# A change to a kernel

A Trainium2 kernel in raw Bass. Each change is traced through the code before it is run; then its result is given, and at the end why.

## The inputs

From the reference program:

~~~python
D_MODEL = 1024
BATCH = 1
SEQ = 512
DEPTH = 2
GRID_W = 64
CTX_LEN = 256
EPS = 1e-6
NEG_INF = -1e30
MIX_WIDTH = D_MODEL
A_GROUPS = 4
A_CHUNK = 128
A_WIDTH = MIX_WIDTH // 2
A_GDIM = A_WIDTH // A_GROUPS
B_HEADS = 8
B_WIDTH = MIX_WIDTH - A_WIDTH
B_HDIM = B_WIDTH // B_HEADS
NA_ROWS = 8
NA_COLS = 16
NA_QCB = NA_COLS
NA_KCB = 2 * NA_COLS
C_HEADS = 16
C_KV_HEADS = 4
C_HDIM = D_MODEL // C_HEADS
C_QBLOCK = 128
ROPE_THETA = 10000.0
D_FF = 2816
CONV_W = 3
N_EVEN = (DEPTH + 1) // 2
N_ODD = DEPTH // 2
IN_AB = 2 * A_WIDTH + 3 * B_WIDTH
IN_C = (C_HEADS + 2 * C_KV_HEADS) * C_HDIM
HEAD_DIM = 64
MLA_HEADS = 6
MLA_NOPE = 64
MLA_ROPE = 32
MLA_V = 64
MLA_QK = MLA_NOPE + MLA_ROPE
Q_LORA = 256
KV_LORA = 128
SWA_HEADS = 6
SWA_KV_HEADS = 2
SWA_GROUP = SWA_HEADS // SWA_KV_HEADS
WINDOW = 128
SB_HEADS = 4
BLOCK = 128
NUM_BUCKETS = 32
MAX_DISTANCE = 128
MLA_WIDTH = MLA_HEADS * MLA_V
SWA_WIDTH = SWA_HEADS * HEAD_DIM
SB_WIDTH = SB_HEADS * HEAD_DIM
def setup_inputs(seed=0):
    out = dict(first_inputs(seed))
    for name, value in second_inputs(seed + 1).items():
        if name != "x":
            out[name + "_2"] = value
    return out
def setup_inputs(seed=0):
    import zlib
    import numpy as np
    out = dict(_drawn_inputs(seed))
    spreads = {}
    factors = {'a_b_s': 2.946,
     'a_v_g': 5.291,
     'b_rpb': 5.953,
     'c_q_g': 8.0,
     'c_k_g': 8.0,
     'conv_b': 5.393,
     'q_a_norm_2': 8.0,
     'mla_q_norm_2': 8.0,
     'mla_k_norm_2': 8.0,
     'swa_q_norm_2': 7.894,
     'swa_k_norm_2': 8.0,
     'sinks_2': 200.0,
     'rel_bias_2': 2.862}
    for name, (base, spread) in spreads.items():
        noise = np.random.default_rng([zlib.crc32(name.encode()), seed]).standard_normal(out[name].shape)
        drawn = base * np.exp(spread * noise) if base else spread * noise
        out[name] = __import__('jax').numpy.asarray(drawn.astype(out[name].dtype))
    for name, factor in factors.items():
        out[name] = (out[name] * factor).astype(out[name].dtype)
    return out
~~~

## The kernel

This version passes the check below. Parts that the changes do not touch are left out, as marked.

~~~python
from contextlib import ExitStack
import numpy as np
import concourse.bass as bass
from concourse import mybir
F32 = mybir.dt.float32
F32R = mybir.dt.float32r
I32 = mybir.dt.int32
ALU = mybir.AluOpType
ACT = mybir.ActivationFunctionType
AX_X = mybir.AxisListType.X
P = 128
D = 1024
KT = D // P
TX = 512
TC = 256
T0 = TX + TC
# ... lines 17 to 19 left out
BANK = 512
CH = 1024
RAW = 6
# ... lines 23 to 29 stand in the diff
THETA = 10000.0
QC = [8 * b + i + 4 * j for b in range(2) for i in range(4) for j in range(2)]
# ... lines 32 to 38 stand in the diff
    NCOL += _k
def parts(T):
# ... lines 41 to 47 stand in the diff
        self.K, self.sem = K, K.sem
        self.base, self.c_next = dict(K.total), len(K.chunks)
        counts = self.counts()
        self.ring_before, K.ring_now = K.ring_now, None
# ... lines 52 to 56 left out
    def counts(self):
        return {}
    def at(self, name, n=0):
        return self.base.get(name, 0) + n
    def ring(self, T):
        return 3 if T == T0 else 6
    def ring_counts(self, T, n):
        self.ring_T = T
        R = self.ring(T)
        c = {f"out_free{s}": len(range(s, n, R)) for s in range(R)}
        c["out_ready"] = n
        return c
    def slot(self, T, i, n=None):
        w = 1024 if T == T0 else 512
        s = i % self.ring(T)
        return self.K.pf[:, s * w:s * w + (T if n is None else n)]
# ... lines 73 to 94 left out
    def ahead(self, sp):
        for c in range(RAW):
            load_chunk(self.K, sp, self.c_next + c)
    def sp(self, e): pass
    def pe(self, e): pass
    def act(self, e): pass
    def dve(self, e): pass
# ... lines 102 to 104 left out
def up_chunk(K, w, col, used, n=P):
# ... lines 106 to 108 left out
def load_chunk(K, sp, c, n=0, src=None):
    if c < K.loaded or c >= len(K.chunks):
        return
    K.loaded = c + 1
    own, a, b, _ = K.chunks[c]
    src = own if src is None else src
    if c >= RAW:
        sp.wait_ge(K.sem["w_lo"], c - RAW + 1 + n * LC)
    dst = K.raw[:, c % RAW, 0:a * b].rearrange("p (a b) -> p a b", a=a)
    sp.dma_start(dst, src).then_inc(K.sem[f"raw_in{c % RAW}"], 16)
def split_hi(K, act, c, n=0):
# ... lines 120 to 123 left out
    if c >= HL:
        act.wait_ge(K.sem["out_ready"], K.chunks[c - HL][3] + n * LT)
    act.activation(K.whi[:, c % HL, 0:a * b], K.raw[:, c % RAW, 0:a * b], ACT.Copy).then_inc(K.sem["w_hi"], 1)
def split_lo(K, pool, c, n=0):
# ... lines 128 to 130 left out
    pool.wait_ge(K.sem["w_hi"], c + 1 + n * LC)
    pool.tensor_tensor(K.wlo[:, c % HL, 0:a * b], K.raw[:, c % RAW, 0:a * b],
                       K.whi[:, c % HL, 0:a * b].bitcast(F32), ALU.subtract).then_inc(K.sem["w_lo"], 1)
def chunk_ops(K, pe, c, n=0):
    pe.wait_ge(K.sem["w_lo"], c + 1 + n * LC)
    _, a, b, _ = K.chunks[c]
    return [w[:, c % HL, 0:a * b].rearrange("p (a b) -> p a b", a=a) for w in (K.whi, K.wlo)]
def three(pe, out, lhs, rhs, first, last):
    (lh, ll), (rh, rl) = lhs, rhs
    pe.matmul(out, lh, rh, start=first, stop=False)
    pe.matmul(out, lh, rl, start=False, stop=False)
# ... lines 142 to 175 stand in the diff
        K = self.K
        self.settled(e)
        e.wait_ge(K.sem["rows_in"], self.at("rows_in", 16 * len(self.vectors)))
        for v in range(len(self.vectors)):
            e.activation(self.row(v), K.ada_acc[:, v, :], ACT.Silu).then_inc(self.sem["silu_ready"], 1)
# ... lines 181 to 208 stand in the diff
        self.K, self.tasks, self.t0, self.rows = K, tasks, K.ada_tasks, K.rows
# ... lines 210 to 224 stand in the diff
                     K.w_ada_rows[bass.ds((8 * t + q) * P + n * (16 * P), P), :]).then_inc(there, 16)
    def acc(self, dve, i, q, n=0):
        K, t = self.K, self.t0 + i
# ... lines 228 to 230 left out
        if c > 0:
            dve.wait_ge(K.sem["ada_used"], c + n * 16)
        if q == 0 and t > 0:
            dve.wait_ge(K.sem["ada_read"], t + n * 2)
        last = len(self.tasks[i]) - 1
        for v in range(last + 1):
            ins = dve.tensor_tensor_reduce(out=chunk if v == last else K.ada_acc[:, 0, :], in0=chunk, in1=self.rows.row(v),
                                           scale=1.0, scalar=0.0, op0=ALU.mult, op1=ALU.add,
                                           accum_out=K.ada_sum[:, 8 * v + q:8 * v + q + 1])
        ins.then_inc(K.sem["ada_used"], 1)
# ... lines 241 to 265 stand in the diff
    e.wait_ge(ph.free(T, i), ph.is_read(T, i))
    e.scalar_tensor_tensor(out=tmp, in0=tmp, scalar=-0.5 / n, in1=r, op0=ALU.mult, op1=ALU.mult).then_inc(K.sem["dve_step"], 1)
    e.wait_ge(K.sem["dve_step"], K.step())
    e.scalar_tensor_tensor(out=r, in0=tmp, scalar=1.5, in1=r, op0=ALU.add, op1=ALU.mult).then_inc(K.sem["dve_step"], 1)
    e.wait_ge(K.sem["dve_step"], K.step())
class Modulated(Phase):
# ... lines 272 to 275 left out
    def gains(self, e, s):
        K = self.K
        g, _, scale = self.pre[s]
        e.scalar_tensor_tensor(
            out=K.coef[:, 16 * s + 8:16 * s + 16], in0=K.mod[:, scale:scale + 8],
            scalar=1.0, in1=K.cols[:, g:g + 8], op0=ALU.add, op1=ALU.mult).then_inc(K.sem["dve_step"], 1)
        e.wait_ge(K.sem["dve_step"], K.step())
    def high(self, e):
        K = self.K
        for k in range(8):
            e.wait_ge(self.sem["xm_full"], self.at("xm_full", k + 1))
            for s, (a, w) in enumerate(parts(self.T)):
                shift = self.pre[s][1] + k
                ins = e.activation(K.xhi[:, k, a:a + w], self.product(k)[:, a:a + w], ACT.Identity,
                                   bias=K.mod[:, shift:shift + 1])
            ins.then_inc(self.sem["xm_hi"], 1)
    def low(self, e):
        K, T = self.K, self.T
# ... lines 294 to 312 left out
class Norm(Modulated):
    def __init__(self, K, T, post, pre):
        self.T, self.post, self.pre = T, post, pre
        self.norm_y = post is not None and post[0][0] is not None
        self.sums = self.norm_y + (pre is not None)
        super().__init__(K)
        self.y_read = K.y_read if post is not None else None
    def counts(self):
        c = self.ring_counts(self.T, self.sums)
        c.update(sq_ready=8 * self.sums, sq_used=7 * self.sums, r0_ready=self.sums)
# ... lines 323 to 327 left out
    def h_there(self, act, k):
        if self.post is not None:
            act.wait_ge(self.sem["h_ready"], self.at("h_ready", k + 1))
    def squares(self, act, n, src, ready):
        K, T = self.K, self.T
# ... lines 333 to 337 left out
        act.wait_ge(self.sem["out_ready"], self.at("out_ready", n + 1))
        act.activation(K.rstd[:, 0:T], self.slot(T, n), ACT.Abs_reciprocal_sqrt, bias=K.eps[:, 0:1]).then_inc(self.sem["r0_ready"], 1)
    def act(self, e):
        K, T = self.K, self.T
        if self.norm_y:
            self.squares(e, 0, K.y, self.y_read)
        if self.pre is not None:
            self.squares(e, self.sums - 1, K.h, self.h_there)
            self.high(e)
    def pe(self, e):
        K, T = self.K, self.T
# ... lines 349 to 356 left out
    def rsqrt(self, e, n):
        e.wait_ge(self.sem["r0_ready"], self.at("r0_ready", n + 1))
        newton(self, e, self.slot(self.T, n), self.K.rstd[:, 0:self.T], self.K.t2[:, 1, 0:self.T], self.T, n)
    def dve(self, e):
        K, T = self.K, self.T
# ... lines 362 to 369 left out
                ins.then_inc(K.sem["dve_step"], 1)
                e.wait_ge(K.sem["dve_step"], K.step())
# ... lines 372 to 380 left out
                    e.tensor_tensor(K.t2[:, k % 2, 0:T], src, K.rstd[:, 0:T], ALU.mult).then_inc(K.sem["dve_step"], 1)
                    e.wait_ge(K.sem["dve_step"], K.step())
# ... lines 383 to 388 left out
        if self.pre is not None:
            if self.post is not None:
# ... lines 391 to 396 stand in the diff
        super().__init__(K)
        self.h_done, self.ada_read, self.summed = K.h_done, K.ada_tasks, 0
        self.split_after, self.done = [], 0
        K.phases[-2].norm = self
    def counts(self):
        return dict(sq_ready=8, sq_used=8, r0_ready=1, xm_full=8, xm_hi=8, x_ready=8)
# ... lines 403 to 407 left out
    def sum(self, e, k):
        if k < 0:
            return
        if k == 0:
            e.wait_ge(self.sem["ada_read"], self.ada_read)
# ... lines 413 to 416 left out
    def pe(self, e):
        for k in range(self.summed, 8):
            self.sum(e, k)
    def squared(self, e, k):
        K = self.K
# ... lines 422 to 432 left out
        K = self.K
# ... lines 434 to 441 left out
        K = self.K
# ... lines 443 to 445 left out
        e.scalar_tensor_tensor(out=tmp, in0=self.total(), scalar=EPS, in1=r, op0=ALU.add, op1=ALU.mult).then_inc(K.sem["dve_step"], 1)
        e.wait_ge(K.sem["dve_step"], K.step())
        e.scalar_tensor_tensor(out=tmp, in0=tmp, scalar=-0.5, in1=r, op0=ALU.mult, op1=ALU.mult).then_inc(K.sem["dve_step"], 1)
        e.wait_ge(K.sem["dve_step"], K.step())
        e.scalar_tensor_tensor(out=r, in0=tmp, scalar=1.5, in1=r, op0=ALU.add, op1=ALU.mult).then_inc(K.sem["dve_step"], 1)
        e.wait_ge(K.sem["dve_step"], K.step())
        self.low(e)
class Gate:
    def __init__(self, gate, factor):
        self.gate, self.factor = gate, factor
    def begin(self, K, e):
        e.tensor_scalar(K.coef[:, 0:8], K.mod[:, self.gate:self.gate + 8], self.factor, None,
                        ALU.mult).then_inc(K.sem["dve_step"], 1)
        e.wait_ge(K.sem["dve_step"], K.step())
# ... lines 460 to 462 left out
class Proj(Phase):
    def __init__(self, K, T, w, jobs, x_wait=None, tasks=(), gate=None):
        self.T, self.x_wait, self.gate, self.norm = T, x_wait, gate, None
        self.half = T // P // 2
        self.products = []
        c = len(K.chunks)
        for job in jobs:
            col, n, tok, _ = job
            own = tuple(range(c, c + (n // P if n > P else 1)))
# ... lines 472 to 474 left out
        self.ada = Ada(K, list(tasks))
        self.c0 = len(K.chunks)
        for i, ((col, n, tok, _), t, own) in enumerate(self.products):
            if t:
                continue
            cols = list(range(col, col + n, P))
# ... lines 481 to 485 left out
    def counts(self):
        return self.ring_counts(self.T, len(self.products))
# ... lines 488 to 490 left out
    def sp(self, e):
        self.ahead(e)
        for i in range(self.n):
            load_chunk(self.K, e, self.c0 + i + HL)
            for g, q in self.rows_at(i):
                self.ada.load(e, g, q)
    def two(self, w, own, k):
        s = [c % HL for c in own]
        if len(s) == 1:
# ... lines 500 to 505 stand in the diff
        for i in range(pair):
            self.take(e, T, i)
        ws = [chunk_ops(K, e, own[0]) for _, _, own in self.products[:pair]]
        for k in range(8) if pair else ():
            self.x_wait(e, k)
            for i, (wh, wl) in enumerate(ws):
                n = self.products[i][0][1]
                for a, w in parts(T):
                    ins = three(e, self.slot(T, i)[0:n, a:a + w], (wh[:, k, :], wl[:, k, :]),
# ... lines 515 to 522 stand in the diff
                    if i == 0 and self.x_wait:
                        self.x_wait(e, k)
                    for a, w in parts(T):
                        ins = three(e, self.slot(T, i)[0:n, a:a + w], (wh[:, k, :], wl[:, k, :]),
# ... lines 527 to 536 stand in the diff
                                    (self.two(K.whi, own, k), self.two(K.wlo, own, k)), k == 0, k == 7)
            ins.then_inc(self.sem["out_ready"], 1)
            if self.norm:
                self.norm.sum(e, i - 3)
    def act(self, e):
        T = self.T
        for i, ((_, n, _, read), tok, own) in enumerate(self.products):
            if tok is None:
# ... lines 545 to 551 left out
                e.wait_ge(self.sem["out_ready"], self.at("out_ready", i + 1))
                read(e, self.slot(T, i)).then_inc(self.free(T, i), 1)
            else:
                e.wait_ge(self.sem["out_ready"], self.at("out_ready", i + 1))
# ... lines 556 to 568 left out
                e.wait_ge(self.sem["out_ready"], self.at("out_ready", m + 1))
# ... lines 570 to 573 left out
class Ffn(Phase):
    def __init__(self, K, T, w_up, w_down, a_col, g_col, conv, tasks, gate=None):
        self.gate, self.norm = gate, None
        self.T, self.w_up, self.w_down, self.a_col, self.g_col, self.conv = T, w_up, w_down, a_col, g_col, conv
        super().__init__(K)
        self.ada = Ada(K, tasks)
# ... lines 580 to 589 left out
        K.y_read = K.h_done = lambda e, k: e.wait_ge(self.free(T, self.down_tile(GRP, k)), self.is_read(T, self.down_tile(GRP, k)))
    def counts(self):
        c = self.ring_counts(self.T, 12 * GRP)
        c.update(tap=4 * GRP if self.conv is not None else 0, gate=2 * GRP, prod=2 * GRP, act_hi=2 * GRP,
                 act_lo=2 * GRP)
        return c
# ... lines 596 to 612 left out
    def run(self, e, body, mod=False):
# ... lines 614 to 633 left out
        K = self.K
# ... lines 635 to 666 left out
        K, T = self.K, self.T
# ... lines 668 to 681 left out
                                ins.then_inc(self.sem["out_ready"], 1)
# ... lines 683 to 690 left out
                    ins.then_inc(self.sem["out_ready"], 1)
# ... lines 692 to 703 left out
                    ins.then_inc(self.sem["out_ready"], 1)
# ... lines 705 to 708 left out
        K, T = self.K, self.T
# ... lines 710 to 714 left out
                    e.wait_ge(self.sem["out_ready"], self.at("out_ready", t + 1 + n * LT))
# ... lines 716 to 729 left out
                    e.wait_ge(self.sem["out_ready"], self.at("out_ready", self.down_tile(j - 1, 7) + 1 + n * LT))
# ... lines 731 to 739 left out
        K, T = self.K, self.T
# ... lines 741 to 769 left out
                e.wait_ge(self.sem["out_ready"], self.at("out_ready", t + 1 + n * LT))
# ... lines 771 to 789 left out
        ins.then_inc(self.K.sem["dve_step"], 1)
        e.wait_ge(self.K.sem["dve_step"], self.steps0 + 4 * j + q + 1 + n * 8)
    def pool(self, e):
        K, T = self.K, self.T
        def body(e, j, n):
# ... lines 795 to 803 left out
            if j > 0:
# ... lines 805 to 815 stand in the diff
        nt = T0 // P
        for t in range(nt):
            ins = e.bn_stats(K.bst[:, t * 6:t * 6 + 6], K.vtok[:, t, :])
        ins.then_inc(K.sem["dve_step"], 1)
        e.wait_ge(K.sem["dve_step"], K.step())
        for t in range(nt):
            ins = e.bn_aggr(K.bag[:, t, :], K.bst[:, t * 6:t * 6 + 6])
        ins.then_inc(self.sem["var_ready"], 1)
        e.wait_ge(self.sem["std_ready"], self.at("std_ready", 1))
        e.reciprocal(K.bag[:, :, 1], K.bag[:, :, 1]).then_inc(K.sem["dve_step"], 1)
        e.wait_ge(K.sem["dve_step"], K.step())
        for t in range(nt):
# ... lines 828 to 833 stand in the diff
            bs = K.b_s[:, g * P:(g + 1) * P].unsqueeze(1).to_broadcast([P, nt, P])
            ins = e.scalar_tensor_tensor(out=K.sT[:, g, :].rearrange("p (n i) -> p n i", n=nt), in0=src,
# ... lines 836 to 848 stand in the diff
                ins = e.matmul(self.slot(T0, g)[:, t * P:(t + 1) * P], K.vtok[:, t, g * P:(g + 1) * P],
                               K.w_s[:, g * P:(g + 1) * P], start=True, stop=True)
            ins.then_inc(self.sem["out_ready"], 1)
class Split(Phase):
    def __init__(self, K, srcs, T, ready, first=0):
        self.srcs, self.T, self.first, self.ready = srcs, T, first, ready
        super().__init__(K)
    def counts(self):
        return {"mix_hi": len(self.srcs), "mix_lo": len(self.srcs)}
    def act(self, e):
        K, T = self.K, self.T
        self.drained(e)
        e.wait_ge(self.sem[self.ready], self.at(self.ready))
        for i, src in enumerate(self.srcs):
            e.activation(K.xhi[:, self.first + i, 0:T], src, ACT.Copy).then_inc(self.sem["mix_hi"], 1)
    def pool(self, e):
        K, T = self.K, self.T
        for i, src in enumerate(self.srcs):
# ... lines 867 to 870 left out
    def __init__(self, heads, tiles, out, half=0, biased=False, diag=False, sinks=None):
        self.heads, self.tiles, self.out, self.half = heads, tiles, out, half
        self.biased, self.diag, self.sinks = biased, diag, sinks
class Bias:
    def __init__(self, n, raws, load, prepare, tile, free):
        self.n, self.raws, self.load, self.prepare, self.tile, self.free = n, raws, load, prepare, tile, free
class Attn(Phase):
    def __init__(self, K, groups, bias=None):
        self.groups, self.bias, self.pt_all = groups, bias, K.pt
# ... lines 880 to 887 left out
        self.ada_read = K.ada_tasks
# ... lines 889 to 931 left out
        K, bias = self.K, self.bias
# ... lines 933 to 935 left out
        e.wait_ge(K.sem["ada_read"], self.ada_read)
        e.wait_ge(self.sem["rpb_in"], self.at("rpb_in"))
# ... lines 938 to 947 left out
        bias = self.bias
# ... lines 949 to 957 left out
        K, n = self.K, len(self.steps)
# ... lines 959 to 1055 left out
        K, n = self.K, len(self.steps)
# ... lines 1057 to 1069 left out
                    e.tensor_reduce(m, x[:, w:], AX_X, ALU.max).then_inc(K.sem["dve_step"], 1)
                    e.wait_ge(K.sem["dve_step"], K.step())
                e.tensor_tensor_reduce(out=x[:, 0:w], in0=x[:, 0:w], in1=bias, scale=1.0, scalar=first, op0=ALU.add,
                                       op1=ALU.max, accum_out=m).then_inc(K.sem["dve_step"], 1)
                e.wait_ge(K.sem["dve_step"], K.step())
# ... lines 1075 to 1078 left out
                e.tensor_tensor(d, d, K.causal[:, :], ALU.add).then_inc(K.sem["dve_step"], 1)
                e.wait_ge(K.sem["dve_step"], K.step())
# ... lines 1081 to 1085 left out
                e.tensor_tensor(total, total, self.stat(3, s, j), ALU.add).then_inc(K.sem["dve_step"], 1)
                e.wait_ge(K.sem["dve_step"], K.step())
# ... lines 1088 to 1120 left out
    def counts(self):
        c = self.ring_counts(self.T, len(self.order))
        n = len(self.tiles)
        c.update(sq_ready=n, r0_ready=n, qn_ready=n, qc_ready=sum(t["rope"] is not None for t in self.tiles))
        return c
    def sp(self, e):
        for i in range(len(self.chunks)):
            load_chunk(self.K, e, self.c0 + i)
# ... lines 1129 to 1237 left out
    def __init__(self, K, groups):
        self.groups = groups
        super().__init__(K)
    def counts(self):
        c = self.ring_counts(TX, len(self.groups))
        c.update(sq_ready=sum(len(g[0]) for g in self.groups), sq_used=sum(len(g[0]) - 1 for g in self.groups),
                 r0_ready=len(self.groups), gn_ready=len(self.groups))
        return c
# ... lines 1246 to 1282 left out
    def __init__(self, K):
        self.pos, self.rtmp = K.pos_i, K.rtmp
        super().__init__(K)
    def counts(self):
        return {"ang_ready": 2, "cs_ready": 2}
# ... lines 1288 to 1323 left out
    def act(self, e):
        K = self.K
        e.wait_ge(self.sem["ang_ready"], self.at("ang_ready", 2))
        for t in (K.cosT, K.sinT):
            e.activation(t, t, ACT.Sin).then_inc(self.sem["cs_ready"], 1)
class BiasTable(Phase):
    def __init__(self, K, heads, tables):
        self.pos, self.heads, self.tables = K.pos_i, heads, tables
        super().__init__(K)
    def counts(self):
        return {"bias_ready": 1}
# ... lines 1335 to 1381 left out
    def __init__(self, K, heads, tables):
        self.heads, self.tables = heads, tables
        super().__init__(K)
    def counts(self):
        return {"bias_kept": 16 * len(self.heads)}
# ... lines 1387 to 1393 left out
class Stick(Phase):
    WIDTH = [(4 - kt) * P for kt in range(4)]
    PLACE = [0, 512, 896, 1152]
    def __init__(self, K, heads):
        self.heads, self.pairs = heads, len(heads) // 2
        super().__init__(K)
    def counts(self):
        n, np_ = 8 * self.pairs, self.pairs
        return dict(z_ready=n, st_abs=2 * n, st_e=n, st_nl=n, a_ready=n, lg_ready=n, st_exp=n,
                    so_ready=np_, st_done=np_)
# ... lines 1404 to 1416 left out
    def sp(self, e):
        self.ahead(e)
# ... lines 1419 to 1424 stand in the diff
                e.wait_ge(self.sem["st_nl"], self.at("st_nl", 2 * i - 2))
# ... lines 1426 to 1517 left out
class MlaValues(Phase):
    def __init__(self, K, uq, ukv):
        self.uq, self.ukv = uq, ukv
        super().__init__(K)
    def counts(self):
        return dict(self.ring_counts(TX, 4), mw_in=32)
    def sp(self, e):
        K = self.K
        self.ahead(e)
        e.wait_ge(self.sem["st_done"], self.at("st_done"))
        e.dma_start(K.wuq, self.uq.rearrange("(k p) n -> p k n", p=P)).then_inc(K.sem["mw_in"], 16)
        e.dma_start(K.wukv, self.ukv).then_inc(K.sem["mw_in"], 16)
    def pe(self, e):
# ... lines 1531 to 1533 left out
        for t in range(4):
# ... lines 1535 to 1537 left out
            e.matmul(out, K.ckv[:, 0, t * P:(t + 1) * P], rhs, start=True, stop=True).then_inc(self.sem["out_ready"], 1)
    def act(self, e):
        K = self.K
        for t in range(4):
            e.wait_ge(self.sem["out_ready"], self.at("out_ready", t + 1))
# ... lines 1543 to 1549 stand in the diff
        + [f"raw_in{i}" for i in range(RAW)] + [f"out_free{i}" for i in range(6)]
        + [f"first_rows{i}" for i in range(FIRST)]
# ... lines 1552 to 1554 left out
def tokens_to(dst, col, func=ACT.Copy):
    return lambda e, src, t: e.activation(dst[:, t:t + src.shape[1], col:col + src.shape[2]], src, func)
class Keep:
    def step(self):
        self.steps += 1
        return self.steps
def build(nc, io, out, stop=None):
# ... lines 1562 to 1568 stand in the diff
            return to.enter_context(nc.sbuf_tensor("s_" + name, shape, dt))
        K.sem = {n: ctx.enter_context(nc.semaphore(n)) for n in SEMS}
# ... lines 1571 to 1603 left out
        with ExitStack() as ffn:
            K.y = sb("y", [P, KT, T0], to=ffn)
            K.ahi = sb("ahi", [P, 2, 2, T0], F32R, to=ffn)
# ... lines 1607 to 1614 stand in the diff
                    (K.small[:, 0:192], io["rel_bias"].to_broadcast([P, 192])), (K.posq_i, io["pos_q"]),
                    (sinks, io["sinks"].to_broadcast([P, 12]))]
# ... lines 1617 to 1619 left out
        K.pt = at(4 * n, n)
# ... lines 1621 to 1627 stand in the diff
        ebuf = [x[:, 896 * i:896 * i + 896] for x in (acc_flat, raw_flat) for i in range(2)]
        K.b_posf, K.pos_i = acc_flat[:, 896:1408], acc_flat[:, 1408:1920].bitcast(I32)
        b_acc = [K.ada_raw[:, 0, h * TX:(h + 1) * TX] for h in range(2)]
        K.rpb_rows = nc.dram_tensor("rpb_rows", [120, GRID, P], F32).ap()
        K.bias_dram = nc.dram_tensor("bias_table", [6, P, 512], F32).ap()
        ng = lambda l, i: COLS["norm_g"] + 8 * (4 * l + i)
# ... lines 1634 to 1636 left out
        def proj(T, w, jobs, wait=None, cls=Proj, **kw):
            ph = cls(K, T, w, jobs, **kw)
            if wait:
                ph.x_wait = lambda e, k: wait(ph, e, k)
            return ph
        def w_out(T, w, wait, gate=None):
            ph = proj(T, w, [(m * P, P, False, copy_to(K.y[:, m, 0:T])) for m in range(8)], wait, gate=gate)
# ... lines 1644 to 1668 stand in the diff
            dst = ebuf[h % 4].rearrange("p (j k) -> p j k", j=14)
# ... lines 1670 to 1680 left out
        def own(t, h, n):
            return lambda kt: t[:, kt, h * n:h * n + n]
        groups = []
# ... lines 1684 to 1843 left out
class Load(Phase):
    def __init__(self, K, what):
        self.what, self.tasks = what, K.ada_tasks
        super().__init__(K)
    def counts(self):
        return {"table_in": 16 * len(self.what)}
    def sp(self, e):
# ... lines 1851 to 1853 left out
        e.wait_ge(self.K.sem["ada_read"], self.tasks)
        for dst, src in self.what:
# ... lines 1856 to 1862 stand in the diff
        self.c0 = len(K.chunks)
        for g in range(4):
            up_chunk(K, w, g * P, self.base["out_ready"] + g + 1)
    def counts(self):
        c = self.ring_counts(T0, 4)
        c["ya_done"] = 4
        return c
    def sp(self, e):
        for g in range(4):
            load_chunk(self.K, e, self.c0 + g)
    def pe(self, e):
        K = self.K
        for g in range(4):
# ... lines 1876 to 1881 left out
            ins.then_inc(self.sem["out_ready"], 1)
# ... lines 1883 to 1890 left out
    def dve(self, e):
        K = self.K
        for g in range(4):
            e.wait_ge(self.free(T0, g), self.is_read(T0, g))
            e.tensor_tensor(K.sT[:, g, :], K.sT[:, g, :], K.t1[:, g % 2, :], ALU.mult).then_inc(self.sem["ya_done"], 1)
# ... lines 1896 to 1899 left out
    def __init__(self, K, out, T):
        self.out_ap, self.T, self.h_done = out, T, K.h_done
        super().__init__(K)
# ... lines 1903 to 1932 left out
def lay_out(a):
    f = np.float32
    def col(v):
        return np.ascontiguousarray(v.reshape(-1, P).T)
# ... lines 1937 to 1944 left out
    groups = lambda w, n: w.reshape(D, n, D).transpose(1, 2, 0)
# ... lines 1946 to 1950 left out
    freq = np.zeros((P, 1), f)
# ... lines 1952 to 1958 stand in the diff
        swk=np.concatenate([two(a["swa_k_norm_2"][l]) for l in range(2)], 1),
        mq=np.concatenate([pad(a["mla_q_norm_2"][l]) for l in range(2)], 1),
        mk=np.concatenate([pad(a["mla_k_norm_2"][l]) for l in range(2)], 1),
        q_a=col(a["q_a_norm_2"].reshape(-1)), kv_a=col(a["kv_a_norm_2"].reshape(-1)),
        out_norm=col(on.reshape(-1)), conv=np.concatenate(conv, 1), freq=freq)
# ... lines 1964 to 1970 stand in the diff
    i = np.arange(P)
# ... lines 1972 to 1985 left out
    io = dict(
        xT=a["x"][0].T, ctxT=a["ctx"][0].T, cols=cols, w_ada=w_ada, w_in_ab=a["w_in_ab"][0], w_out_ab=a["w_out_ab"][0],
        w_up=a["w_up"], w_down=a["w_down"], w_s=a["a_w_s"][0].transpose(2, 0, 1).reshape(P, 512),
        b_s=a["a_b_s"][0].reshape(1, 512), rpb=rpb,
        ident=np.eye(P, dtype=f), ones=np.ones((P, P), f), mean_d=np.full((P, P), 1 / D, f),
        causal=np.where(i[None] > i[:, None], f(NEG), f(0)), eps=np.full((P, 1), EPS, f),
# ... lines 1992 to 1995 left out
        pos_q=a["positions_2"].reshape(4, P).T, sinks=a["sinks_2"].reshape(1, 12),
# ... lines 1997 to 2003 stand in the diff
    from concourse.bass_utils import run_bass_kernel_spmd
    nc = bacc.Bacc("TRN2", target_bir_lowering=False, num_devices=1, dynamic_dma_scratch_size=1024)
    arrays = lay_out({name: np.asarray(value) for name, value in inputs.items()})
    io = {name: nc.dram_tensor(name, a.shape, mybir.dt.from_np(a.dtype), kind="ExternalInput").ap()
# ... lines 2008 to 2012 left out
~~~

## The check

Each version is built for the chip and then run in the instruction-level simulator with its race detector on. The run must end, and the outputs must be finite and agree with the reference within bounds. A version can fail by a data race, a semaphore race, a deadlock, NaN or inf, wrong values, a read of memory that it has not written, or a refusal by the build. The simulator fills memory that was never written with NaN and refuses most reads of bytes that still belong to an earlier tile.

## Change 1, to the kernel above

~~~diff
--- before.py
+++ after.py
@@ -23,7 +23,7 @@
 HL = 3
 EPS = 1e-6
 EARLY = 2
-FIRST = 6
+FIRST = 12
 LOOPS = True
 NEG = -1e30
 GRID = 64
@@ -32,7 +32,7 @@
 QS = [i + 3 * j for i in range(3) for j in range(2)]
 COLS = {}
 NCOL = 0
-for _n, _k in (("norm_g", 64), ("norm_g_2", 48), ("b_ada", 96), ("b_mod", 144),
+for _n, _k in (("c", 16), ("norm_g", 64), ("norm_g_2", 48), ("b_ada", 96), ("b_mod", 144),
                ("a_v_g", 4), ("qg", 1), ("kg", 1), ("swq", 2), ("swk", 2), ("mq", 2), ("mk", 2), ("q_a", 4),
                ("kv_a", 2), ("out_norm", 16), ("conv", 2 * 44 * 4), ("freq", 1), ("half", 1)):
     COLS[_n] = NCOL
@@ -41,7 +41,7 @@
     return [(0, TX)] if T == TX else [(0, TX), (TX, TC)]
 EXTRA_SEMS = ["qn_ready", "qc_ready", "gn_ready", "ang_ready", "cs_ready", "bias_ready", "bias_kept", "z_ready",
               "st_abs", "st_e", "st_nl", "a_ready", "lg_ready", "st_exp", "so_ready", "st_done", "mw_in", "rpb_in",
-              "first_in", "st_used", "table_in"]
+              "st_used", "table_in"]
 AREA = 4 * 4 * T0 + 3072
 class Phase:
     def __init__(self, K):
@@ -142,34 +142,34 @@
     return pe.matmul(out, ll, rh, start=False, stop=last)
 class Start(Phase):
     def counts(self):
-        return {"const_in": 16 * (len(self.K.consts) + 2), "rpb_in": 16, "first_in": 32}
+        return {"x_in": 32, "cols_in": 16, "early_in": 16 * len(self.K.early), "first_silu": 1}
     def sp(self, e):
         K = self.K
-        e.dma_start(K.cols[:, :], K.io["cols"]).then_inc(K.sem["first_in"], 16)
-        e.dma_start(K.ones[:, :], K.io["ones"]).then_inc(K.sem["first_in"], 16)
+        e.dma_start(K.cols[:, :], K.io["cols"]).then_inc(K.sem["cols_in"], 16)
+        e.dma_start(K.h[:, :, 0:TX], K.io["xT"].rearrange("(k p) t -> p k t", p=P)).then_inc(K.sem["x_in"], 16)
+        e.dma_start(K.h[:, :, TX:T0], K.io["ctxT"].rearrange("(k p) t -> p k t", p=P)).then_inc(K.sem["x_in"], 16)
     def act(self, e):
         K = self.K
-        xT, cT = K.io["xT"], K.io["ctxT"]
-        e.dma_start(K.h[:, :, 0:TX], xT.rearrange("(k p) t -> p k t", p=P)).then_inc(K.sem["const_in"], 16)
-        e.dma_start(K.h[:, :, TX:T0], cT.rearrange("(k p) t -> p k t", p=P)).then_inc(K.sem["const_in"], 16)
-        for dst, src in K.consts:
-            e.dma_start(dst, src).then_inc(K.sem["const_in"], 16)
-        e.dma_start(K.rpb_rows, K.io["rpb"].unsqueeze(1).to_broadcast([120, GRID, P])).then_inc(K.sem["rpb_in"], 16)
+        for dst, src in K.early:
+            e.dma_start(dst, src).then_inc(K.sem["early_in"], 16)
+        e.wait_ge(K.sem["cols_in"], 16)
+        e.activation(K.ada_sum[:, :], K.cols[:, COLS["c"]:COLS["c"] + 16], ACT.Silu).then_inc(K.sem["first_silu"], 1)
+        e.wait_ge(K.sem["early_in"], 16 * len(K.early))
     def dve(self, e):
-        e.wait_ge(self.K.sem["first_in"], 32)
+        e.wait_ge(self.K.sem["cols_in"], 16)
+        e.wait_ge(self.K.sem["early_in"], 16 * len(self.K.early))
     def pe(self, e):
-        e.wait_ge(self.K.sem["first_in"], 32)
+        e.wait_ge(self.K.sem["early_in"], 16 * len(self.K.early))
 class SiluRows(Phase):
-    def __init__(self, K, vectors, start=False):
-        self.vectors, self.start = vectors, start
+    def __init__(self, K, vectors):
+        self.vectors = vectors
         super().__init__(K)
     def counts(self):
         return {"rows_in": 16 * len(self.vectors), "silu_ready": len(self.vectors)}
     def sp(self, e):
         K = self.K
-        if not self.start:
-            self.ahead(e)
-            e.wait_ge(self.sem["bias_ready"], self.at("bias_ready"))
+        self.ahead(e)
+        e.wait_ge(self.sem["bias_ready"], self.at("bias_ready"))
         for v, c in enumerate(self.vectors):
             e.dma_start(K.ada_acc[:, v, :], K.io["c_rows"][c:c + 1, :].to_broadcast([P, D])).then_inc(K.sem["rows_in"], 16)
     def act(self, e):
@@ -181,28 +181,31 @@
     def row(self, v):
         if v == 0:
             return self.K.pf[:, 6 * BANK:8 * BANK]
-        return self.K.pf[:, 4 * BANK:6 * BANK] if self.start else self.K.ada_acc[:, 1, :]
+        return self.K.ada_acc[:, 1, :]
     def dve(self, e):
         e.wait_ge(self.sem["silu_ready"], self.at("silu_ready", len(self.vectors)))
 class Begun(Phase):
+    def counts(self):
+        return {"const_in": 16 * len(self.K.consts), "rpb_in": 16}
     def loaded(self, e):
-        e.wait_ge(self.K.sem["const_in"], 16 * (len(self.K.consts) + 2))
+        e.wait_ge(self.K.sem["const_in"], 16 * len(self.K.consts))
+    def sp(self, e):
+        K = self.K
+        self.ahead(e)
+        e.dma_start(K.rpb_rows, K.io["rpb"].unsqueeze(1).to_broadcast([120, GRID, P])).then_inc(K.sem["rpb_in"], 16)
     def act(self, e):
-        self.loaded(e)
         for c in range(HL):
             split_hi(self.K, e, c)
     def pool(self, e):
-        self.loaded(e)
         for c in range(HL):
             split_lo(self.K, e, c)
+        self.loaded(e)
     def dve(self, e):
-        self.loaded(e)
         for name, n, scale in (("qg", 1, 0.125), ("swq", 2, 0.125), ("mq", 2, 96 ** -0.5)):
             gain = self.K.cols[:, COLS[name]:COLS[name] + n]
             ins = e.tensor_scalar(gain, gain, scale, None, ALU.mult)
         ins.then_inc(self.K.sem["dve_step"], 1)
         e.wait_ge(self.K.sem["dve_step"], self.K.step())
-    def pe(self, e):
         self.loaded(e)
 class Ada:
     def __init__(self, K, tasks):
@@ -210,15 +213,12 @@
         K.ada_tasks += len(tasks)
     def place(self, c):
         K = self.K
-        if c < 8 * EARLY:
-            return K.ada_first[:, c % FIRST, :], K.sem[f"first_rows{c % FIRST}"], 16 * (c // FIRST + 1)
-        return K.ada_raw[:, c % 2, :], K.sem[f"ada_in{c % 2}"], 16 * ((c - 8 * EARLY) // 2 + 1)
+        return K.ada_raw[:, c % 2, :], K.sem[f"ada_in{c % 2}"], 16 * (c // 2 + 1)
     def load(self, sp, i, q, n=0):
         K, t = self.K, self.t0 + i
         c = 8 * t + q
-        places = FIRST if c < 8 * EARLY else 2
-        if c >= places:
-            sp.wait_ge(K.sem["ada_used"], c - places + 1 + n * 16)
+        if c >= 2:
+            sp.wait_ge(K.sem["ada_used"], c - 1 + n * 16)
         dst, there, _ = self.place(c)
         sp.dma_start(dst, K.io["w_ada"][t + 2 * n, q * P:(q + 1) * P, :]
                      if isinstance(n, int) else
@@ -241,25 +241,11 @@
     def finish(self, dve, i, n=0):
         K, t = self.K, self.t0 + i
         dve.wait_ge(K.sem["ada_used"], 8 * (t + 1) + n * 16)
-        b = COLS["b_ada"] + 8 * t
+        b = COLS["b_ada"] + 8 * (t + EARLY)
         for v, dst in enumerate(self.tasks[i]):
             ins = dve.tensor_tensor(K.mod[:, bass.ds(dst + n * 16, 8)], K.ada_sum[:, v * 8:v * 8 + 8],
                                     K.cols[:, bass.ds(b + n * 16, 8)], ALU.add)
         ins.then_inc(K.sem["ada_read"], 1)
-class AdaOnly(Phase):
-    def __init__(self, K, tasks):
-        super().__init__(K)
-        self.ada = Ada(K, tasks)
-    def sp(self, e):
-        for i in range(len(self.ada.tasks)):
-            for q in range(8):
-                self.ada.load(e, i, q)
-            self.ahead(e)
-    def dve(self, e):
-        for i in range(len(self.ada.tasks)):
-            for q in range(8):
-                self.ada.acc(e, i, q)
-            self.ada.finish(e, i)
 def newton(ph, e, total, r, tmp, T, i, n=1):
     K = ph.K
     e.scalar_tensor_tensor(out=tmp, in0=total, scalar=n * EPS, in1=r, op0=ALU.add, op1=ALU.mult).then_inc(ph.free(T, i), 1)
@@ -391,6 +377,69 @@
                 e.wait_ge(self.sem["h_ready"], self.at("h_ready", 8))
             self.rsqrt(e, self.sums - 1)
             self.low(e)
+class FirstNorm(Norm):
+    def __init__(self, K, T, pre, tasks):
+        self.tasks = tasks
+        super().__init__(K, T, None, pre)
+    def counts(self):
+        n = len(self.tasks)
+        c = super().counts()
+        c.update(first_used=8 * n, first_row=n, first_col=n)
+        return c
+    def sp(self, e):
+        K = self.K
+        for c in range(8 * len(self.tasks)):
+            if c >= FIRST:
+                e.wait_ge(self.sem["first_used"], c - FIRST + 1)
+            t, k = divmod(c, 8)
+            e.dma_start(K.ada_first[:, c % FIRST, :], K.io["w_first"][k * P:(k + 1) * P, t * D:(t + 1) * D]).then_inc(
+                K.sem[f"first_rows{c % FIRST}"], 16)
+    def rows(self, t):
+        return self.K.pf[0:2, (2 + 2 * t) * BANK:(4 + 2 * t) * BANK]
+    def columns(self, t):
+        return self.K.pf[:, (6 + t) * BANK:(6 + t) * BANK + 16]
+    def pe(self, e):
+        K = self.K
+        super().pe(e)
+        e.wait_ge(K.sem["first_silu"], 1)
+        for c in range(8 * len(self.tasks)):
+            t, k = divmod(c, 8)
+            e.wait_ge(K.sem[f"first_rows{c % FIRST}"], 16 * (c // FIRST + 1))
+            for a in range(0, D, BANK):
+                ins = e.matmul(self.rows(t)[:, a:a + BANK], K.ada_sum[:, 2 * k:2 * k + 2],
+                               K.ada_first[:, c % FIRST, a:a + BANK], start=(k == 0), stop=(k == 7))
+            ins.then_inc(self.sem["first_used"], 1)
+        for t in range(len(self.tasks)):
+            e.wait_ge(self.sem["first_row"], t + 1)
+            for m in range(8):
+                ins = e.matmul(self.columns(t)[:, 2 * m:2 * m + 2], K.ada_raw[0:2, t, m * P:(m + 1) * P], K.ident[0:2, 0:2],
+                               start=True, stop=True)
+            ins.then_inc(self.sem["first_col"], 1)
+    def h_there(self, act, k):
+        act.wait_ge(self.K.sem["x_in"], 32)
+    def act(self, e):
+        K = self.K
+        self.squares(e, 0, K.h, self.h_there)
+        for dst, src in K.consts:
+            e.dma_start(dst, src).then_inc(K.sem["const_in"], 16)
+        for t in range(len(self.tasks)):
+            e.wait_ge(self.sem["first_used"], 8 * t + 8)
+            e.activation(K.ada_raw[0:2, t, :], self.rows(t), ACT.Copy).then_inc(self.sem["first_row"], 1)
+        self.high(e)
+    def dve(self, e):
+        K = self.K
+        e.wait_ge(K.sem["x_in"], 32)
+        self.rsqrt(e, 0)
+        for t, dst in enumerate(self.tasks):
+            e.wait_ge(self.sem["first_col"], t + 1)
+            b = COLS["b_ada"] + 8 * t
+            for v in range(2):
+                ins = e.tensor_tensor(K.mod[:, dst[v]:dst[v] + 8], self.columns(t)[:, v::2], K.cols[:, b:b + 8], ALU.add)
+            ins.then_inc(K.sem["dve_step"], 1)
+            e.wait_ge(K.sem["dve_step"], K.step())
+        for s in range(2):
+            self.gains(e, s)
+        self.low(e)
 class PreNorm(Modulated):
     def __init__(self, K, pre):
         self.T, self.pre = TX, [pre]
@@ -500,6 +549,19 @@
             return w[:, s[0], k * P:(k + 1) * P].unsqueeze(1).to_broadcast([P, 2, P])
         step = abs(s[1] - s[0])
         return w[:, min(s):min(s) + step + 1:step, k * P:(k + 1) * P]
+    def tok_out(self, i, t):
+        return self.slot(self.T, i)[:, t * 2 * P:(t + 1) * 2 * P].rearrange("p (j c) -> p j c", j=2)
+    def first_wave(self, e):
+        K = self.K
+        own = self.products[0][2]
+        e.wait_ge(K.sem["w_lo"], own[-1] + 1)
+        for k in range(8):
+            self.x_wait(e, k)
+            for i in range(2):
+                for t in (0, 2):
+                    q = (self.products[i][1] + t) * P
+                    three(e, self.tok_out(i, t), (K.xhi[:, k, q:q + P], K.xlo[:, k, q:q + P]),
+                          (self.two(K.whi, own, k), self.two(K.wlo, own, k)), k == 0, k == 7)
     def pe(self, e):
         K, T = self.K, self.T
         pair = 2 if self.x_wait and all(tok is None for _, tok, _ in self.products[:2]) else 0
@@ -515,8 +577,14 @@
                                 (K.xhi[:, k, a:a + w], K.xlo[:, k, a:a + w]), k == 0, k == 7)
                 if k == 7:
                     ins.then_inc(self.sem["out_ready"], 1)
+        early = 2 if self.x_wait and self.products[0][1] is not None and T == T0 else 0
+        for i in range(early):
+            self.take(e, T, i)
+        if early:
+            self.first_wave(e)
         for i, ((_, n, _, _), tok, own) in list(enumerate(self.products))[pair:]:
-            self.take(e, T, i)
+            if i >= early:
+                self.take(e, T, i)
             if tok is None:
                 wh, wl = chunk_ops(K, e, own[0])
                 for k in range(8):
@@ -527,10 +595,10 @@
                                     (K.xhi[:, k, a:a + w], K.xlo[:, k, a:a + w]), k == 0, k == 7)
             else:
                 e.wait_ge(K.sem["w_lo"], own[-1] + 1)
-                for t in range(self.half):
-                    out = self.slot(T, i)[:, t * 2 * P:(t + 1) * 2 * P].rearrange("p (j c) -> p j c", j=2)
+                for t in range(self.half) if i >= early else (1,):
+                    out = self.tok_out(i, t)
                     for k in range(8):
-                        if i == 0 and t == 0 and self.x_wait:
+                        if i == 0 and t == 0 and not early and self.x_wait:
                             self.x_wait(e, k)
                         q = (tok + t) * P
                         ins = three(e, out, (K.xhi[:, k, q:q + P], K.xlo[:, k, q:q + P]),
@@ -805,11 +873,9 @@
                 for q in range(2):
                     split_lo(K, e, self.down_chunk_of(j, q) + HL, n)
         self.run(e, body)
-class Gmlp(Phase):
-    def counts(self):
-        c = self.ring_counts(T0, 4)
-        c.update(var_ready=1, std_ready=1, v_ready=1)
-        return c
+class GmlpNorm(Phase):
+    def counts(self):
+        return dict(var_ready=1, std_ready=1, v_ready=1)
     def dve(self, e):
         K = self.K
         self.drained(e)
@@ -828,6 +894,16 @@
             ins = e.tensor_scalar(K.vtok[:, t, :], K.vtok[:, t, :], K.bag[:, t, 0:1], K.bag[:, t, 1:2],
                                   ALU.subtract, ALU.mult)
         ins.then_inc(self.sem["v_ready"], 1)
+    def act(self, e):
+        K = self.K
+        e.wait_ge(self.sem["var_ready"], self.at("var_ready", 1))
+        e.activation(K.bag[:, :, 1], K.bag[:, :, 1], ACT.Sqrt, bias=K.eps[:, 0:1]).then_inc(self.sem["std_ready"], 1)
+class GmlpMix(Phase):
+    def counts(self):
+        return self.ring_counts(T0, 4)
+    def dve(self, e):
+        K = self.K
+        nt = T0 // P
         for g in range(4):
             e.wait_ge(self.sem["out_ready"], self.at("out_ready", g + 1))
             src = self.slot(T0, g).rearrange("p (n i) -> p n i", n=nt)
@@ -836,13 +912,10 @@
                                          scalar=K.cols[:, COLS["a_v_g"] + g:COLS["a_v_g"] + g + 1], in1=bs,
                                          op0=ALU.mult, op1=ALU.add)
             ins.then_inc(self.free(T0, g), 1)
-    def act(self, e):
-        K = self.K
-        e.wait_ge(self.sem["var_ready"], self.at("var_ready", 1))
-        e.activation(K.bag[:, :, 1], K.bag[:, :, 1], ACT.Sqrt, bias=K.eps[:, 0:1]).then_inc(self.sem["std_ready"], 1)
     def pe(self, e):
         K = self.K
-        e.wait_ge(self.sem["v_ready"], self.at("v_ready", 1))
+        e.wait_ge(K.sem["const_in"], 16 * len(K.consts))
+        e.wait_ge(self.sem["v_ready"], self.at("v_ready"))
         for g in range(4):
             self.take(e, T0, g)
             for t in range(T0 // P):
@@ -1419,6 +1492,7 @@
     def pe(self, e):
         K = self.K
         self.drained(e)
+        e.wait_ge(self.sem["table_in"], self.at("table_in"))
         def logits(p, kt):
             i = 4 * p + kt
             if i >= 2:
@@ -1543,7 +1617,7 @@
             e.activation(K.va[:, t, :], self.slot(TX, t)[:, 0:384], ACT.Copy).then_inc(self.free(TX, t), 1)
 L0X, L0C, L1X, L1C, M2 = 0, 96, 48, 144, (192, 264)
 NMOD = 336
-SEMS = (["const_in", "silu_ready", "rows_in", "w_hi", "w_lo", "out_ready", "dve_step", "ada_used", "ada_read",
+SEMS = (["const_in", "x_in", "cols_in", "early_in", "first_silu", "first_used", "first_row", "first_col", "silu_ready", "rows_in", "w_hi", "w_lo", "out_ready", "dve_step", "ada_used", "ada_read",
          "sq_ready", "sq_used", "r0_ready", "h_ready", "xm_full", "xm_hi", "x_ready", "tap", "gate", "prod",
          "act_hi", "act_lo", "var_ready", "std_ready", "v_ready", "mix_hi", "mix_lo", "s_ready", "nm_ready",
          "p_exp", "p_ready", "t_ready", "t_copied", "pv_ready", "e_ready", "s_shared", "o_hi", "o_done", "ya_done", "stored"]
@@ -1562,7 +1636,7 @@
     K = Keep()
     K.nc, K.io, K.total, K.phases, K.chunks, K.ada_tasks, K.steps = nc, io, {}, [], [], 0, 0
     K.loaded = 0
-    K.ring_now = None
+    K.ring_now = K.rows = None
     K.w_ada_rows = io["w_ada"].rearrange("g r n -> (g r) n")
     with ExitStack() as ctx:
         def sb(name, shape, dt=F32, to=ctx):
@@ -1607,8 +1681,8 @@
             K.alo = sb("alo", [P, 2, 2, T0], F32R, to=ffn)
         area = sb("area", [P, AREA])
         at = lambda a, n, **kw: area[:, a:a + n]
-        K.consts = [(K.ident[:, :], io["ident"]),
-                    (K.mean_d[:, :], io["mean_d"]), (K.causal[:, :], io["causal"]), (K.eps[:, :], io["eps"]),
+        K.early = [(K.mean_d[:, :], io["mean_d"]), (K.eps[:, :], io["eps"]), (K.ident[:, :], io["ident"])]
+        K.consts = [(K.causal[:, :], io["causal"]), (K.ones[:, :], io["ones"]),
                     (K.wmask[:, :], io["wmask"]), (K.rot64[:, :], io["rot64"]), (K.ones64[:, :], io["ones64"]),
                     (K.rot96[:, :], io["rot96"]), (K.above[:, :], io["above"]),
                     (K.after[:, :], io["after"]), (K.before[:, :], io["before"]),
@@ -1621,7 +1695,7 @@
         K.vtok = at(n, n).rearrange("p (t c) -> p t c", t=6)
         qT = at(2 * n, n).rearrange("p (g t) -> p g t", g=4)
         kT = at(3 * n, n).rearrange("p (g t) -> p g t", g=4)
-        K.w_s, K.b_s = at(2 * n, 512), at(2 * n + 512, 512)
+        K.w_s, K.b_s = at(4 * n + 1024, 512), at(4 * n + 1536, 512)
         K.consts += [(K.w_s, io["w_s"]), (K.b_s, io["b_s"].to_broadcast([P, 512]))]
         acc_flat = K.ada_acc[:, :, :].rearrange("p a n -> p (a n)")
         raw_flat = K.ada_raw[:, :, :].rearrange("p a n -> p (a n)")
@@ -1644,25 +1718,24 @@
             K.y_read = K.h_done = lambda e, k: e.wait_ge(ph.free(T, k), ph.is_read(T, k))
         Start(K)
         mods = [(L0X + 8 * g, L0C + 8 * g) if g < 8 else (L0X + 8 * g,) for g in range(12)]
-        K.rows = SiluRows(K, (0, 1), start=True)
         K.ada_first = at(0, FIRST * D).rearrange("p (a n) -> p a n", a=FIRST)
-        AdaOnly(K, mods[0:EARLY])
+        FirstNorm(K, T0, [(ng(0, 0), L0X, L0X + 8), (ng(0, 0), L0C, L0C + 8)], mods[0:EARLY])
         Begun(K)
         Load(K, [(K.pos_i, io["pos"].to_broadcast([P, TX]))])
-        Norm(K, T0, None, [(ng(0, 0), L0X, L0X + 8), (ng(0, 0), L0C, L0C + 8)])
         w_in = io["w_in_ab"]
         proj(T0, w_in, [(512 + g * 256, 256, True, tokens_to(K.vtok, g * 256, ACT.Gelu_apprx_tanh)) for g in range(2)],
              x_ready)
         first_table = [at(4 * n, TX)]
         BiasTable(K, [0], first_table)
-        Gmlp(K)
-        U(K, w_in)
         BiasKeep(K, [0], first_table)
+        GmlpNorm(K)
+        K.rows = SiluRows(K, (0, 1))
         jobs = [(1024 + g * P, P, False, copy_to(qT[:, g, :], scale=0.125)) for g in range(4)]
         jobs += [(1536 + g * P, P, False, copy_to(kT[:, g, :])) for g in range(4)]
-        jobs += [(2048 + g * 256, 256, True, tokens_to(K.vtok, g * 256)) for g in range(2)]
-        K.rows = SiluRows(K, (0, 1))
         proj(T0, w_in, jobs, tasks=mods[EARLY:5])
+        GmlpMix(K)
+        U(K, w_in)
+        proj(T0, w_in, [(2048 + g * 256, 256, True, tokens_to(K.vtok, g * 256)) for g in range(2)])
         Split(K, [K.sT[:, g, :] for g in range(4)], T0, "ya_done")
         rpb = K.rpb_rows
         def na_load(h):
@@ -1856,7 +1929,7 @@
             e.dma_start(dst, src).then_inc(self.K.sem["table_in"], 16)
     def _wait(self, e):
         e.wait_ge(self.sem["table_in"], self.at("table_in", 16 * len(self.what)))
-    dve = pool = pe = _wait
+    dve = pool = _wait
 class U(Phase):
     def __init__(self, K, w):
         super().__init__(K)
@@ -1952,7 +2025,7 @@
     freq[64:80, 0] = freq[80:96, 0] = f(THETA) ** (-np.arange(16, dtype=f) / 16)
     two = lambda v: pad(np.concatenate([v, v]))
     parts_ = dict(
-        norm_g=col(a["norm_g"].reshape(-1)),
+        c=np.stack([col(a["c"][0]), col(a["c_ctx"])], 2).reshape(P, 16), norm_g=col(a["norm_g"].reshape(-1)),
         norm_g_2=col(a["norm_g_2"].reshape(-1)), b_ada=col(a["b_ada"].reshape(-1)), b_mod=col(a["b_mod_2"].reshape(-1)),
         a_v_g=col(a["a_v_g"][0]), qg=two(a["c_q_g"][0]), kg=two(a["c_k_g"][0]),
         swq=np.concatenate([two(a["swa_q_norm_2"][l]) for l in range(2)], 1),
@@ -1964,7 +2037,7 @@
     cols = np.zeros((P, NCOL), f)
     for n, v in parts_.items():
         cols[:, COLS[n]:COLS[n] + v.shape[1]] = v
-    w_ada = np.concatenate([groups(a["w_ada"][0], 6), groups(a["w_ada"][1], 6), groups(a["w_mod_2"][0], 9),
+    w_ada = np.concatenate([groups(a["w_ada"][0], 6)[EARLY:], groups(a["w_ada"][1], 6), groups(a["w_mod_2"][0], 9),
                             groups(a["w_mod_2"][1], 9)], 0)
     rpb = np.zeros((120, P), f)
     rpb[:, 48:79] = a["b_rpb"][0].reshape(120, 31)
@@ -1997,7 +2070,7 @@
         w_qkv_c=heads_in(a["w_qkv_c"][0], QC, 0, 1), w_out_c=heads_in(a["w_out_c"][0], QC, 0, 0),
         w_in2=heads_in(a["w_in_2"], QS, 416, 2), w_out2=heads_in(a["w_out_2"], QS, 384, 1),
         w_gu1=a["w_ffn1_gu_2"], w_dn1=a["w_ffn1_down_2"], w_gu2=a["w_ffn2_gu_2"], w_dn2=a["w_ffn2_down_2"],
-        uq=a["w_uq_2"], ukv=a["w_ukv_2"], c_rows=np.stack([a["c"][0], a["c_ctx"], a["c_2"][0]]))
+        uq=a["w_uq_2"], ukv=a["w_ukv_2"], w_first=a["w_ada"][0][:, 0:EARLY * D], c_rows=np.stack([a["c"][0], a["c_ctx"], a["c_2"][0]]))
     return {n: np.ascontiguousarray(v) for n, v in io.items()}
 def kernel(**inputs):
     import concourse.bacc as bacc
~~~

### Trace

1. Hunks in order.
- `FIRST` 6 to 12.
- `cols` gains 16 columns "c" at index 0.
- `first_in` is dropped.
- `Start` is rebuilt on `x_in`, `cols_in`, `early_in`, `first_silu`.
- `SiluRows` loses its start form.
- `Begun` issues `rpb_rows` on SP and waits for consts later.
- `Ada` places only in `ada_raw`, and its bias is offset by `EARLY`.
- `AdaOnly` is removed and `FirstNorm` added, using PSUM banks 0 to 7, `ada_sum`, `ada_first`, `ada_raw`.
- `Proj` gets `first_wave`.
- `Gmlp` is split into `GmlpNorm` and `GmlpMix`.
- `Stick.pe` waits `table_in`, while `Load` drops its PE wait.
- `SEMS`, `K.early` and `K.consts` change, and `w_s`/`b_s` move.
- Phases are reordered. `w_ada` loses two groups and `w_first` is added.

2. Space in `area`. AREA is 16*768+3072 = 15360 and n is 3072. `ada_first` covers 0..12288. `first_table` is 12288..12800, `w_s` 13312..13824, `b_s` 13824..14336. Does the const DMA, concurrent with `ada_first`, overlap it? The ranges are disjoint and inside AREA. `w_s` had to leave 2n, since `qT` is now written before `GmlpMix`. It now lies inside `K.pt` (12288..15360), first used by attention after `GmlpMix`. `cols` grows 64 bytes; the total is not printed.

3. Start. Act issues the three early loads, waits `cols_in` 16, then writes `ada_sum` (16 wide) with Silu. PE waits `early_in` 48 in `Start.pe`, then `first_silu` 1. `mean_d`, `eps` and `ident` are all early. Both x loads share `x_in`, but every printed wait is for the full 32, so partial counts of two DMAs cannot satisfy it. Readers of h wait 32 in `h_there` and in `FirstNorm.dve`.

4. Weight loads. c=0..11 go to places 0..11 with no wait. c=12 waits `first_used` 1, and c=15 waits 4. PE at c=0 waits `first_rows0` 16, and at c=12 waits 32. The second increment on place 0 follows `first_used` 1, hence follows PE's first wait, so no semaphore ambiguity. Total `first_used` is 16, as `counts` says; `first_row` and `first_col` are 2 each.

5. Matmul shapes. `lhsT` is `ada_sum[:, 2k:2k+2]` [128,2], `rhs` [128,512], out [2,512] in one bank. `rows(0)` is banks 2,3 and `rows(1)` banks 4,5; each bank has one group with start at k=0. The host stack gives index 2k+v, matching. The transpose step uses `lhsT` [2,128] and `ident[0:2,0:2]`, giving [128,2] at columns 2m. Eight starts share a bank, but each group is one matmul; the Trainium skill says `first_mm` clears bits, not data, so earlier columns survive. `columns(t)[:, v::2]` yields 8 elements.

6. PSUM collisions. Act reads banks 2,3 after `first_used` 8 while PE writes 4,5. DVE reads bank 6 after `first_col` 1 while PE writes 7. The norm sum sits in banks 0,1. In the next projection, slot 1 is banks 2,3, and slot 2 is banks 4,5. PE has already waited `first_row` 1 and 2, so Act's copies are finished. Banks 6,7 are next written by Act in `SiluRows`. Act has passed `xm_full` in `high`, and DVE issues that after its `dve_step` waits on the column reads.

7. `ada_sum` is reused by DVE at `Ada` t=0 with no `ada_read` wait. Is PE's read finished? DVE waited `first_col` 2, which PE issues after all its row matmuls. Ordered.

8. `ada_raw[0:2,t,:]` is read by PE, later written by the SP loads of `Ada`. On DVE, `first_col` covers it. On Pool, `Begun.pool` waits `w_hi`, from Act after `high`, after `xm_full`, after `first_col`. Then the SP loads c=0,1 into `ada_raw` come after the `bias_ready` wait in `SiluRows.sp`. That also covers `pos_i` in `ada_acc`. `Load.sp` now waits `ada_read` 0, but `ada_acc` has no earlier user.

9. Consts. Act issues them after `squares`, which depends only on the x loads and PE sums. DVE waits `const_in` in `Begun.dve`, Pool likewise. Can this cycle? Act does not need DVE before issuing them, so no. PE lost its wait; `GmlpMix.pe` has it before `w_s`, and later PE consts follow that. The printed lines show no PE read of a late const in between.

10. `Ada` numbering. Task t now reads `w_ada[t]`, with `groups(...)[EARLY:]` in front, and the bias column `8*(t+EARLY)`. At t=0 both are group 2, which is `mods[2]`. Place parity for c=0 is 0 with count 16, and c=2 waits `ada_used` 1. Removing two tasks keeps pair parity for the looped form.

11. `first_wave`. `half` is 3; products 0 and 1 share the first job's chunks. `tok_out(i,0)` is bank 0 first half, t=2 is the next bank's first half, t=1 the first bank's second half. Interleaved over k are t=0 and t=2 for i=0,1: four open groups in four banks. Would t=1's start spoil t=0? Group t=0 closed at k=7, so clearing bits does no damage. The later loop visits only `(1,)` for i<2, and its last matmul increments `out_ready` once per product. In-order matmul completion covers the wave. `x_wait` is called for each k=0..7 before that k of `xhi`/`xlo` is read.

12. Chunk stream. First projection has chunks 0..3, the q/k projection 4..11, U 12..15, values 16..19. `Begun.sp` loads 0..5. `BiasKeep.sp` ahead covers 4..9, waiting at most `w_lo` 4, supplied by the first projection. The q/k loop reaches c0+7+3 = 14 and U adds 15; values call ahead at 16. No chunk is skipped. `rows_at`, spreading 24 rows over 8 rather than 12 products, is left out.

13. Reorder hazards. `vtok` is normalised, then held through q/k, which write only 2n and 3n. `GmlpMix.pe` waits `v_ready` 1. Values overwrite `vtok` on Act after `out_ready` from PE matmuls that follow `GmlpMix` in PE order. Row Silu in banks 6,7 is outside the T0 ring (banks 0..5). `GmlpNorm.act` precedes `SiluRows.act`, so DVE's `std_ready` wait is met. BiasKeep on SP needs `bias_ready`, fed by the earlier `table_in`.

14. Weighing. No printed line gives a race, cycle or wrong index. Remaining risk lies in unseen parts: `rows_at`, `drained`, scratch placement in the norm, and the byte total. The riskiest new access is the write of `ada_raw[0:2, t, :]` and its PE read before the SP loads of `Ada` reuse it, closed by `e.wait_ge(self.sem["first_col"], t + 1)`. The forecast is a pass.

Verdict before the run: it passes the check (chance of passing: 79 in 100).

### Result

The version passed the check. It also gave the right result on a Trainium2 chip.

## Why change 1 passed

A near version failed with a data race:

~~~text
PsumBankConflict: PSUM bank conflict (core 0): DVE READ(psum) and the earlier PE WRITE(psum) both use PSUM bank 6, partitions 0-31, and nothing orders them: the earlier instruction is PE instruction #64 and engine DVE is only synchronized with PE instructions through #56.
Prior Instruction I-2088 :  PE Matmult out=[dt.float32@psum_set+3102:[[4096, 128], [1, 2]]] in=[dt.float32@s_ident_set:[[128, 2], [1, 2]], dt.float32@s_ada_raw_set+1920:[[2048, 2], [1, 128]]] start_tensor_calc=True stop_tensor_calc=True tile_size=(32, 128) tile_position=(0, 0)  update:S[first_col]++1
[cut]
~~~

From that version to this one:

~~~diff
--- before.py
+++ after.py
@@ -398,5 +398,5 @@
         return self.K.pf[0:2, (2 + 2 * t) * BANK:(4 + 2 * t) * BANK]
     def columns(self, t):
-        return self.K.pf[:, 6 * BANK + 16 * t:6 * BANK + 16 * t + 16]
+        return self.K.pf[:, (6 + t) * BANK:(6 + t) * BANK + 16]
     def pe(self, e):
         K = self.K
~~~

The easiest place to break is the handover of the transposed columns. PE fills `columns(0)` with eight matmuls and raises `first_col`. DVE waits `first_col` 1 and reads `self.columns(t)[:, v::2]`, while PE may already be writing `columns(1)`.

`return self.K.pf[:, (6 + t) * BANK:(6 + t) * BANK + 16]` puts the two in banks 6 and 7, so each DVE read meets only a bank whose matmuls its own `first_col` wait covers.

The near version put both in bank 6, at columns 0 and 16. Its message names a PE write at `psum_set+3102`. That is 3072 + 16 + 14, so t=1, m=7, and the other operand `s_ada_raw_set+1920` (1024 + 896) agrees. DVE was synchronized through PE #56 and the write is #64, eight later, so the reader is likely the t=0 column add.

The bytes differ; only the bank is shared. The rule is the Trainium skill's PSUM page: different engines on one bank and 32-partition quadrant must be ordered, whatever the address. The message applies the same rule to bank 6, partitions 0-31.

Act's read of `rows(0)` in banks 2 and 3 is likewise apart from PE's writes to banks 4 and 5.

The trace in hindsight. Step 6 decided it: "DVE reads bank 6 after `first_col` 1 while PE writes 7". Recounted, that is right, and the near version's run confirms that one shared bank fails.

Step 14 ranked the `ada_raw` handover as the riskiest access; the near version broke on the bank of the column tiles, which step 6 had already closed. Steps 2, 9 and 12 rested partly on left-out lines: the memory total, later PE reads of constants, and `rows_at`. The build and the run settle the memory total and find no unwritten read or hang. The chip run, reported separately, gave the right result.

To carry over. When a change adds small PSUM tiles that one engine fills in turn while another reads the earlier one, compute each tile's bank and not only its columns. Tiles sharing a bank and quadrant need the reader's wait to cover every matmul into that bank, or the next write to wait for the read.
